# A change to a kernel

A Trainium2 kernel in Tile. Each change is traced through the code before it is run; then its result is given, and at the end why.

## The inputs

From the reference program:

~~~python
D_MODEL = 1024
BATCH = 1
SEQ = 1024
DEPTH = 2
MIX_WIDTH = D_MODEL
ATT_WIDTH = MIX_WIDTH // 2
FOURIER_WIDTH = MIX_WIDTH - ATT_WIDTH
N_HEADS = 8
HEAD_DIM = ATT_WIDTH // (2 * N_HEADS)
V_HEAD_DIM = 2 * HEAD_DIM
N_FGROUPS = 4
FGROUP_DIM = FOURIER_WIDTH // N_FGROUPS
IN_COLS = 3 * ATT_WIDTH + FOURIER_WIDTH
D_FF = ((8 * D_MODEL + 3 * 256 - 1) // (3 * 256)) * 256
Q_BLOCK = 128
LN_EPS = 1e-5
SUBLN_EPS = 1e-5
ALPHA = (2.0 * DEPTH) ** 0.25
BETA = (8.0 * DEPTH) ** -0.25
LAMBDA_STD = 0.1
kernel_name = 'hymba_diffattn_fnet_deepnorm_encoder'
_drawn_inputs = setup_inputs
def setup_inputs(seed: int = 0) -> dict:
    key = jax.random.key(seed)
    ks = jax.random.split(key, 16)
    f32 = jnp.float32
    nrm = lambda k, shape: jax.random.normal(k, shape, f32)
    return {
        'x': nrm(ks[0], (BATCH, SEQ, D_MODEL)),
        'ln_in_g': 1.0 + 0.01 * nrm(ks[1], (D_MODEL,)),
        'ln_in_b': 0.01 * nrm(ks[2], (D_MODEL,)),
        'w_in': nrm(ks[3], (DEPTH, D_MODEL, IN_COLS)) * D_MODEL ** -0.5,
        'lam_params': LAMBDA_STD * nrm(ks[4], (DEPTH, 4, HEAD_DIM)),
        'subln_g': 1.0 + 0.01 * nrm(ks[5], (DEPTH, V_HEAD_DIM)),
        'w_f': nrm(ks[6], (DEPTH, N_FGROUPS, FGROUP_DIM, FGROUP_DIM)) * FGROUP_DIM ** -0.5,
        'b_f': 0.01 * nrm(ks[7], (DEPTH, FOURIER_WIDTH)),
        'w_o': nrm(ks[8], (DEPTH, MIX_WIDTH, D_MODEL)) * (MIX_WIDTH ** -0.5 * BETA),
        'ln1_g': 1.0 + 0.01 * nrm(ks[9], (DEPTH, D_MODEL)),
        'ln1_b': 0.01 * nrm(ks[10], (DEPTH, D_MODEL)),
        'w_gu': nrm(ks[11], (DEPTH, D_MODEL, 2 * D_FF)) * D_MODEL ** -0.5,
        'w_down': nrm(ks[12], (DEPTH, D_FF, D_MODEL)) * (D_FF ** -0.5 * BETA),
        'ln2_g': 1.0 + 0.01 * nrm(ks[13], (DEPTH, D_MODEL)),
        'ln2_b': 0.01 * nrm(ks[14], (DEPTH, D_MODEL)),
    }
def setup_inputs(seed=0):
    import zlib
    import numpy as np
    out = dict(_drawn_inputs(seed))
    spreads = {}
    factors = {'ln_in_g': 4.741,
     'ln_in_b': 2.824,
     'lam_params': 4.736,
     'subln_g': 35.763,
     'b_f': 33.919,
     'ln1_g': 3.685,
     'ln1_b': 3.479,
     'ln2_g': 3.815,
     'ln2_b': 3.603}
    for name, (base, spread) in spreads.items():
        noise = np.random.default_rng([zlib.crc32(name.encode()), seed]).standard_normal(out[name].shape)
        drawn = base * np.exp(spread * noise) if base else spread * noise
        out[name] = __import__('jax').numpy.asarray(drawn.astype(out[name].dtype))
    for name, factor in factors.items():
        out[name] = (out[name] * factor).astype(out[name].dtype)
    return out
~~~

## The kernel

This version passes the check below. Parts that the changes do not touch are left out, as marked.

~~~python
import itertools
import math
from contextlib import ExitStack, nullcontext
import numpy as np
import concourse.bass as bass
import concourse.tile as tile
from concourse import mybir
from concourse.masks import make_identity
from concourse._compat import with_exitstack
F32 = mybir.dt.float32
F16 = mybir.dt.float16
F32R = mybir.dt.float32r
AF = mybir.ActivationFunctionType
ALU = mybir.AluOpType
AX = mybir.AxisListType
P = 128
S = 1024
D = 1024
DEPTH = 2
NT = S // P
ND = D // P
ATT = 512
NH = 8
HD = 32
VD = 64
NG = 4
DFF = 2816
NF = DFF // P
QW = 2
TILES = [4, 5, 6, 7, 0, 1, 2, 3]
HOLD = 5
PRE = 4, 3
OFF = [(5, 4), (5, 4), (5, 4), (4, 3)]
GROUPS = [1] + [2] * 9 + [3]
FIRST, LAST = GROUPS[0], NF - GROUPS[-1]
UNITS1 = [0, 0, 1, 2, 1, 2, 2, 0, 2, 2, 2, 2, 0, 0]
UNITS = [2] * 14
LAG = 3
LASTU = [2] * 14 + [0] * 7
EA, EB = False, True
PLAN = {("3", 0): ["L2"], ("3", 1): ["R2"],
# ... lines 42 to 47 left out
AHEAD = {("3", i) for i in range(4)}
LOOK = 4
ALPHA = (2.0 * DEPTH) ** 0.25
EPS = 1e-5
LAM_INIT = [0.8 - 0.6 * math.exp(-0.3 * l) for l in range(DEPTH)]
BIG = 3.0e38
def f32(t):
    return t.bitcast(F32)
@with_exitstack
def encoder(ctx: ExitStack, tc: tile.TileContext, x, ln_in_g, ln_in_b, w_in, lam_params, subln_g,
            w_f, b_f, w_o, ln1_g, ln1_b, w_gu, w_down, ln2_g, ln2_b, dist_c, dft_c, grp_c, qsc_c, out):
    nc = tc.nc
    sb = ctx.enter_context(tc.tile_pool(name="sb", bufs=1))
    ps = ctx.enter_context(tc.tile_pool(name="ps", bufs=1, space=bass.MemoryType.PSUM))
    dr = ctx.enter_context(tc.tile_pool(name="dr", bufs=1, space=bass.MemoryType.DRAM))
    BUFS = {"v": 8, "stk": 4, "stq": 4, "aT": 6, "E": 6, "raw": 4, "w": 2, "st": 2, "su": 2, "on": 3, "dist": 1, "ot": 1}
    cnt = [0]
    def nm(s):
        cnt[0] += 1
        return f"{s}_{cnt[0]}"
    swap = [0]
    def blk(tag, shape=(P, 1024), dt=F32):
        if tag == "s":
            swap[0] ^= 1
            tag = ("su", "st")[swap[0]]
        return sb.tile(list(shape), dt, tag=tag, name=nm(tag), bufs=BUFS[tag])
    def small(shape, tag, bufs, dt=F32):
        return sb.tile(list(shape), dt, tag=tag, name=nm(tag), bufs=bufs)
    alt = [0]
    def bank(tag=None):
        if tag is None:
            alt[0] ^= 1
            tag = ("mm", "tr")[alt[0]]
        return ps.tile([P, 512], F32, tag=tag, name=nm(tag), bufs=2)
    def dbank():
        return ps.tile([P, 1024], F32, tag="S", name=nm("S"), bufs=2)
    def load(o, i):
        nc.sync.dma_start(out=o, in_=i)
    ident = sb.tile([P, P], F32, tag="ident", name="ident")
    make_identity(nc, ident)
    zero = sb.tile([P, 2], F32, tag="zero", name="zero")
    nc.gpsimd.memset(zero, 0.0)
    for shape, tag in (([P, 2, 6], "bst"), ([P, 4], "bmv")):
        nc.gpsimd.memset(small(shape, tag, 4), 0.0)
    mhalf = sb.tile([P, 1], F32, tag="mhalf", name="mhalf")
    nc.gpsimd.memset(mhalf, -0.5)
    qsc = sb.tile([P, NH // 2], F32, tag="qsc", name="qsc")
    load(qsc, qsc_c)
    bfT = sb.tile([P, DEPTH, NG], F32, tag="bfT", name="bfT")
    subg = sb.tile([P, DEPTH], F32, tag="subg", name="subg")
    nlam = sb.tile([P, DEPTH], F32, tag="nlam", name="nlam")
    lams = sb.tile([P, DEPTH, 2], F32, tag="lams", name="lams")
    hTh = sb.tile([P, ND, S], F32R, tag="hTh", name="hTh")
    hTl = sb.tile([P, ND, S], F32R, tag="hTl", name="hTl")
    h_dram = dr.tile([NT, P, D], F32, tag="h_dram", name="h_dram")
    u_dram = dr.tile([NG, P, S], F32, tag="u_dram", name="u_dram")
    a_dram = dr.tile([NH, P, ATT], F32, tag="a_dram", name="a_dram")
    def split(hi, lo, src, hi_eng, lo_eng):
        if hi_eng is nc.scalar:
            nc.scalar.copy(hi, src)
        else:
            hi_eng.tensor_copy(out=hi, in_=src)
        lo_eng.tensor_tensor(out=lo, in0=src, in1=f32(hi), op=ALU.subtract)
    def mm3(o, ah, al, bh, bl, start, stop, more=False):
        nc.tensor.matmul(o, ah, bh, start=start, stop=False, skip_group_check=more)
        nc.tensor.matmul(o, ah, bl, start=False, stop=False, skip_group_check=more)
        return nc.tensor.matmul(o, al, bh, start=False, stop=stop, skip_group_check=more)
    def load_params():
        lamp = blk("raw", (P, DEPTH, 4 * HD))
        lamm = blk("raw", (P, DEPTH, 2, HD))
        for l in range(DEPTH):
            load(bfT[:, l, :], b_f[l].rearrange("(g p) -> p g", p=P))
            for half in range(2):
                load(subg[half * VD:(half + 1) * VD, l:l + 1], subln_g[l].rearrange("(d o) -> d o", o=1))
            load(lamp[:, l, :], lam_params[l].rearrange("a d -> (a d)").partition_broadcast(P))
        lv = lamp.rearrange("p l (a b d) -> p l a b d", a=2, b=2)
        for l in range(DEPTH):
            nc.vector.tensor_tensor(out=lamm[:, l], in0=lv[:, l, :, 0, :], in1=lv[:, l, :, 1, :], op=ALU.mult)
            nc.vector.tensor_reduce(out=lams[:, l, :], in_=lamm[:, l], op=ALU.add, axis=AX.X)
            nc.scalar.activation(lams[:, l, :], lams[:, l, :], AF.Exp)
            nc.vector.tensor_tensor(out=nlam[:, l:l + 1], in0=lams[:, l, 1:2], in1=lams[:, l, 0:1], op=ALU.subtract)
            nc.vector.tensor_scalar_add(nlam[:, l:l + 1], nlam[:, l:l + 1], -LAM_INIT[l])
            nc.vector.tensor_scalar_mul(subg[:, l:l + 1], subg[:, l:l + 1], math.sqrt(VD) * (1.0 - LAM_INIT[l]))
    def load_dist(act=False):
        dist = blk("dist", (P, 2048), F16)
        for c in range(4):
            t = blk("raw", (P, 480))
            load(t, dist_c[:, c * 480:(c + 1) * 480])
            if act:
                nc.scalar.copy(dist[:, c * 480:(c + 1) * 480], t)
            else:
                nc.vector.tensor_copy(out=dist[:, c * 480:(c + 1) * 480], in_=t)
        return dist
    def load_ln(g, b):
        t = [blk("E"), blk("E")]
        load(t[0], g.partition_broadcast(P))
        load(t[1], b.partition_broadcast(P))
        return t
    def layer_norm(r, gb, eng=None, store=None):
        st = small([P, 2, 6], "bst", 4)
        for k in range(2):
            nc.vector.bn_stats(out=st[:, k, :], in_=r[:, k * 512:(k + 1) * 512])
        mv = small([P, 4], "bmv", 4)
        nc.vector.bn_aggr(out=mv[:, 0:2], in_=st)
        rs, nmr = mv[:, 2:3], mv[:, 3:4]
        nc.vector.tensor_scalar_add(rs, mv[:, 1:2], EPS)
        nc.gpsimd.tensor_tensor(out=rs, in0=rs, in1=mhalf, op=ALU.pow)
        nc.vector.tensor_scalar(out=nmr, in0=mv[:, 0:1], scalar1=rs, scalar2=-1.0, op0=ALU.mult, op1=ALU.mult)
        for c in [slice(0, D)] if store is None else [slice(0, D // 2), slice(D // 2, D)]:
            nc.scalar.activation(r[:, c], r[:, c], AF.Identity, bias=nmr, scale=rs)
            nc.vector.tensor_tensor(out=r[:, c], in0=r[:, c], in1=gb[0][:, c], op=ALU.mult)
            (eng or nc.gpsimd).tensor_tensor(out=r[:, c], in0=r[:, c], in1=gb[1][:, c], op=ALU.add)
            if store is not None:
                load(store[:, c], r[:, c])
    def transpose_in(r, i):
        for half in range(2):
            pt = bank("tr").rearrange("p (a b) -> p a b", a=4)
            for j in range(4):
                c = (half * 4 + j) * P
                nc.tensor.transpose(pt[:, j, :], r[:, c:c + P], ident)
            hi = hTh[:, half * 4:half * 4 + 4, i * P:(i + 1) * P]
            lo = hTl[:, half * 4:half * 4 + 4, i * P:(i + 1) * P]
            split(hi, lo, pt, nc.scalar, nc.vector)
    VH = 256
    def load_v(l):
        ts = []
        for k in range(4):
            t = blk("E", (P, 2, 2, VH), F32R)
            raw = blk("raw", (P, 2, VH))
            load(raw, w_in[l, k * 256:(k + 1) * 256, 2 * ATT:2 * ATT + VH].rearrange("(a p) c -> p a c", p=P))
            split(t[:, 0], t[:, 1], raw, nc.scalar, nc.vector if k % 2 and l == 0 else nc.gpsimd)
            ts.append(t)
        return ts
    def proj_v(i, ws):
        o = bank('mm')[:, 0:VH]
        sl = slice(i * P, (i + 1) * P)
        for dt in range(ND):
            w = ws[dt // 2]
            mm3(o, hTh[:, dt, sl], hTl[:, dt, sl], w[:, 0, dt % 2, :], w[:, 1, dt % 2, :], dt == 0, dt == ND - 1)
        t = blk("v", (P, 4, 4, VD), F32R)
        src = o.rearrange("p (a b d) -> p a b d", a=2, b=2)
        split(t[:, 0:2, 0::3, :], t[:, 0:2, 1:3, :], src, nc.scalar, nc.vector)
        return t
    def load_w128(l, c0, tag="w"):
        wh = blk(tag, (P, ND, P), F32R)
        wl = blk(tag, (P, ND, P), F32R)
        for part in range(2):
            raw = blk("raw", (P, 4, P))
            load(raw, w_in[l, part * 512:part * 512 + 512, c0:c0 + P].rearrange("(a p) c -> p a c", p=P))
            split(wh[:, part * 4:part * 4 + 4, :], wl[:, part * 4:part * 4 + 4, :], raw, nc.scalar, nc.gpsimd)
        return wh, wl
    def proj_t(wh, wl, half, o):
        sl = slice(half * 512, half * 512 + 512)
        for dt in range(ND):
            anchor[1] = mm3(o, wh[:, dt, :], wl[:, dt, :], hTh[:, dt, sl], hTl[:, dt, sl], dt == 0, dt == ND - 1)
            if dt < ND - 1:
                yield
    def proj_qk(l, pair, stacks):
        srcs = []
        parts = [(qk, half) for qk in range(2) for half in range(2)]
        if pair == 0:
            parts = [(qk, half) for half in ((1, 0) if l else (0, 1)) for qk in range(2)]
        ready = {}
        for n, (qk, half) in enumerate(parts):
            if qk not in ready:
                wh, wl = load_w128(l, qk * ATT + pair * P, "aT" if pair == 0 and qk else "w")
                ready[qk] = wh, wl, blk("s", (P, S), F32R), blk("s", (P, S), F32R)
            wh, wl, hi, lo = ready[qk]
            o = bank("mm")
            sl = slice(half * 512, half * 512 + 512)
            yield from proj_t(wh, wl, half, o)
            if qk == 0:
                sc = qsc[:, pair:pair + 1]
                nc.scalar.activation(hi[:, sl], o, AF.Copy, scale=sc)
                nc.vector.scalar_tensor_tensor(out=lo[:, sl], in0=o, scalar=sc, in1=f32(hi[:, sl]),
                                               op0=ALU.mult, op1=ALU.subtract)
            else:
                split(hi[:, sl], lo[:, sl], o, nc.scalar, nc.vector)
# ... lines 226 to 230 left out
        for c in range(4):
            for qk in range(2):
                t = blk(("stk", "stq")[qk], (P, S), F32R)
                for j in range(4):
                    load(f32(t[j * HD:(j + 1) * HD, :]), f32(srcs[qk][j][c * HD:(c + 1) * HD, :]))
                stacks[qk].append(t)
        yield
    def proj_vt(l, pair, vs):
        wh, wl = load_w128(l, 2 * ATT + pair * P)
        for half in range(2):
            o = bank("mm")
            yield from proj_t(wh, wl, half, o)
            t = blk("raw", (P, 512))
            nc.scalar.copy(t, o)
            yield
            pt = bank("mm").rearrange("p (a b d) -> p a b d", a=4, b=2)
            for j in range(4):
                nc.tensor.transpose(pt[:, j], t[:, j * P:(j + 1) * P], ident)
            for j in range(4):
                v = vs[half * 4 + j]
                split(v[:, pair, 0::3, :], v[:, pair, 1:3, :], pt[:, j], nc.scalar, nc.vector)
    def proj_u(l, g):
        wh, wl = load_w128(l, 3 * ATT + g * P)
        o = bank("mm")
        yield from proj_t(wh, wl, 0, o)
        um = blk("raw", (P, 512))
        nc.scalar.copy(um, o)
        yield
        o = bank("mm")
        yield from proj_t(wh, wl, 1, o)
        up = blk("on", (P, 512))
        nc.vector.tensor_tensor(out=up, in0=o, in1=um, op=ALU.add)
        nc.vector.scalar_tensor_tensor(out=um, in0=o, scalar=-1.0, in1=um, op0=ALU.mult, op1=ALU.add)
        yield
        def tt(o, a, b, op):
            nc.gpsimd.tensor_tensor(out=o, in0=a, in1=b, op=op)
        def one(o, a):
            nc.gpsimd.tensor_copy(out=o, in_=a)
        add, sub = ALU.add, ALU.subtract
        f = blk("raw", (P, 512))
        tt(f[:, 1:256], um[:, 1:256], um[:, 257:512][:, ::-1], sub)
        one(f[:, 0:1], um[:, 0:1])
        tt(f[:, 256:511], um[:, 1:256], um[:, 257:512][:, ::-1], add)
        one(f[:, 511:512], um[:, 256:257])
        load(u_dram[g][:, 0:512], f)
        f = um
        tt(f[:, 256:512], up[:, 0:256], up[:, 256:512], add)
        v = up[:, 0:256]
        tt(v, v, up[:, 256:512], sub)
        tt(f[:, 1:128], v[:, 1:128], v[:, 129:256][:, ::-1], sub)
        one(f[:, 0:1], v[:, 0:1])
        tt(f[:, 128:255], v[:, 1:128], v[:, 129:256][:, ::-1], add)
        one(f[:, 255:256], v[:, 128:129])
        load(u_dram[g][:, 512:1024], f)
        yield
    anchor = [None, None]
    def step(gen):
        with tc.issue_after(anchor[0].ins):
            next(gen, None)
    def scores(blk_, c):
        h, qt, stacks = blk_["h"], blk_["qt"], blk_["stacks"]
        qs, ks = stacks[0][(h % 2) * 2 + c], stacks[1][(h % 2) * 2 + c]
        s = dbank()
        for half in range(2):
            anchor[0] = nc.tensor.matmul(s[:, half * 512:half * 512 + 512], qs[:, qt * P:qt * P + P],
                                         ks[:, half * 512:half * 512 + 512], start=True, stop=True)
        blk_["s"].append(s)
    def bias_min(blk_, c):
        h, qt, s = blk_["h"], blk_["qt"], blk_["s"][c]
        mn = small([P, 1], "mn", 8)
        e = blk("E")
        nc.vector.tensor_tensor_reduce(
            out=e, in0=s, in1=blk_["dist"][:, 896 - P * qt:896 - P * qt + S], op0=ALU.add, op1=ALU.min,
            scale=2.0 ** -(h + 1), scalar=BIG, accum_out=mn)
        blk_["mn"].append(mn)
        blk_["e"].append(e)
    def expo(blk_, c):
        if c == 0:
            blk_["z"] = small([P, 2], "z", 8)
        e = blk_["e"][c]
        nc.scalar.activation(e, e, AF.Exp, bias=blk_["mn"][c], scale=-1.0, accum_out=blk_["z"][:, c:c + 1])
    def combine(blk_):
        z, es, n = blk_["z"], blk_["e"], blk_["n"]
        rho = small([P, 1], "rho", 6)
        nc.vector.reciprocal(rho, z[:, 1:2])
        nc.vector.tensor_scalar(out=rho, in0=rho, scalar1=z[:, 0:1], scalar2=nlam[:, blk_["l"]:blk_["l"] + 1],
                                op0=ALU.mult, op1=ALU.mult)
        z2 = blk_["head"]["z2"][:, blk_["qt"]:blk_["qt"] + 1]
        nc.gpsimd.tensor_tensor(out=z2, in0=z[:, 0:1], in1=z[:, 0:1], op=ALU.mult)
        if n % OFF[n // 16][0] < OFF[n // 16][1]:
            nc.gpsimd.tensor_scalar(out=es[1], in0=es[1], scalar1=rho, scalar2=1.0, op0=ALU.mult, op1=ALU.mult)
            nc.gpsimd.tensor_tensor(out=es[0], in0=es[0], in1=es[1], op=ALU.add)
        else:
            nc.vector.scalar_tensor_tensor(out=es[0], in0=es[1], scalar=rho, in1=es[0], op0=ALU.mult, op1=ALU.add)
    def transpose_a(blk_, kh):
        pt = bank("tr").rearrange("p (a b) -> p a b", a=4)
        for j in range(4):
            c0 = (kh * 4 + j) * P
            anchor[0] = nc.tensor.transpose(pt[:, j, :], blk_["e"][0][:, c0:c0 + P], ident)
        blk_["pt"].append(pt)
    def evac_hi(blk_, kh):
        grp, qq = blk_["grp"], blk_["n"] % QW
        if qq == 0:
            grp["aT"].append([blk("aT", (P, 4, QW * P), F32R) for _ in range(2)])
        nc.scalar.copy(grp["aT"][kh][0][:, :, qq * P:qq * P + P], blk_["pt"][kh])
    def evac_lo(blk_, kh):
        qs = slice((blk_["n"] % QW) * P, (blk_["n"] % QW) * P + P)
        hi, lo = blk_["grp"]["aT"][kh]
        nc.vector.tensor_tensor(out=lo[:, :, qs], in0=blk_["pt"][kh], in1=f32(hi[:, :, qs]), op=ALU.subtract)
    def attn_v(blk_, kh):
        grp, h = blk_["grp"], blk_["h"]
        if kh == 0:
            grp["o"] = bank("mm")
        o = grp["o"][:, :QW * P]
        for kt in range(kh * 4, kh * 4 + 4):
            vt = blk_["vs"][kt].rearrange("p a b d -> p (a b d)")[:, h * P:(h + 1) * P]
            for part in range(2):
                nc.tensor.matmul(o, vt, grp["aT"][kh][part][:, kt % 4, :], start=(kt == 0 and part == 0),
                                 stop=(kt == NT - 1 and part == 1))
    def evac_o(blk_):
        grp = blk_["grp"]
        grp["ot"] = blk_["ot"][:, (blk_["n"] // QW) % 2, :]
        nc.scalar.copy(grp["ot"], grp["o"][:, :QW * P])
    def transpose_o(blk_):
        grp = blk_["grp"]
        grp["po"] = bank("mm").rearrange("p (a b) -> p a b", a=4)
        for qq in range(QW):
            nc.tensor.transpose(grp["po"][:, qq, :], grp["ot"][:, qq * P:qq * P + P], ident)
    def fold_o(blk_):
        pt, hd = blk_["grp"]["po"], blk_["head"]
        if "onat" not in hd:
            full = blk("on", (P, NT + 1, VD))
            hd["full"], hd["onat"] = full, full[:, 1:, :]
            if blk_["h"] == NH - 1:
                nc.gpsimd.memset(full[:, 0, :], 0.0)
        q0 = blk_["qt"] - (QW - 1)
        dst = hd["onat"][:, q0:q0 + QW, :]
        nc.scalar.copy(dst, pt[:, 0:QW, VD:2 * VD])
        nc.vector.tensor_tensor(out=dst, in0=pt[:, 0:QW, 0:VD], in1=dst, op=ALU.add)
    def norm_a(hd, q0, n):
        onat = hd["onat"][:, q0:q0 + n, :]
        sq = blk("on", (P, n, VD))
        nc.gpsimd.tensor_tensor(out=sq, in0=onat, in1=onat, op=ALU.mult)
        rs = small([P, n], "rs", 2)
        nc.vector.tensor_reduce(out=rs, in_=sq, op=ALU.add, axis=AX.X)
        nc.vector.scalar_tensor_tensor(out=rs, in0=hd["z2"][:, q0:q0 + n], scalar=EPS * VD, in1=rs, op0=ALU.mult,
                                       op1=ALU.add)
        nc.gpsimd.tensor_tensor(out=rs, in0=rs, in1=mhalf.broadcast_to([P, n]), op=ALU.pow)
        nc.gpsimd.tensor_tensor(out=onat, in0=onat, in1=rs.unsqueeze(2).broadcast_to([P, n, VD]), op=ALU.mult)
    def emit_half(l, h, hd, half):
        rows = slice((h % 2) * VD, (h % 2) * VD + VD)
        pt = bank("tr")
        for j in range(4):
            k = half * 4 + j
            if h % 2 == 0:
                nc.tensor.transpose(pt[rows, j * P:(j + 1) * P], hd["onat"][:, k, :], ident)
            else:
                win = hd["full"].rearrange("p k d -> p (k d)")[:, k * VD:(k + 2) * VD]
                nc.tensor.transpose(pt[:, j * P:(j + 1) * P], win, ident)
        g = subg[rows, l:l + 1]
        sl = slice(half * 512, half * 512 + 512)
        nc.scalar.activation(hTh[rows, h // 2, sl], pt[rows, :], AF.Copy, scale=g)
        nc.vector.scalar_tensor_tensor(out=hTl[rows, h // 2, sl], in0=pt[rows, :], scalar=g,
                                       in1=f32(hTh[rows, h // 2, sl]), op0=ALU.mult, op1=ALU.subtract)
    def reload(l, pair):
        g = subg[:, l:l + 1]
        for half in range(2):
# ... lines 398 to 408 left out
    def attention(l, vs, dist, first):
# ... lines 410 to 430 left out
        NB = len(blocks)
        def at(k, odd=False):
            return [blocks[k]] if 0 <= k < NB and (not odd or k % QW == QW - 1) else []
# ... lines 434 to 491 left out
        for h, hd, half in late:
# ... lines 493 to 496 left out
    def fourier(l):
# ... lines 498 to 508 left out
        def matrices():
            for j in range(3):
                o = bank("mm")
                nc.tensor.matmul(o, gt[:, j, :], wf.rearrange("p g d -> p (g d)"), start=True, stop=True)
                cs = slice((j % 2) * 512, (j % 2) * 512 + 512)
                split(hTh[:, 2 + j // 2, cs], hTl[:, 2 + j // 2, cs], o, nc.scalar, nc.vector)
                yield
        fold, spec, mids = {}, {}, {}
        def rows(g):
            lh, ll = [blk("s" if g % 2 else "w", (P, 8, P), F32R) for _ in range(2)]
            for half in range(2):
                f = blk("raw", (P, 512))
                load(f, u_dram[g][:, half * 512:half * 512 + 512])
                pt = bank("mm").rearrange("p (a b) -> p a b", a=4)
                for j in range(4):
                    nc.tensor.transpose(pt[:, j, :], f[:, j * P:(j + 1) * P], ident)
                hs_ = slice(half * 4, half * 4 + 4)
                split(lh[:, hs_, :], ll[:, hs_, :], pt, nc.scalar, nc.vector)
                yield
            fold[g] = lh, ll
        def columns(g):
            lh, ll = fold.pop(g)
            def dft(o, terms):
                for n, (k, c0, w) in enumerate(terms):
                    mm3(o, lh[:, k, :], ll[:, k, :], tab[0][:, c0:c0 + w], tab[1][:, c0:c0 + w], n == 0,
                        n == len(terms) - 1)
# ... lines 535 to 555 left out
        def mat(g, a, c0):
            return [t[:, a, c0 + g * P:c0 + (g + 1) * P] for t in (hTh, hTl)]
        def evac(g, view, src):
            dh, dl, bias = view(hTh[:, 4 + g, :]), view(hTl[:, 4 + g, :]), bfT[:, l, g:g + 1]
            nc.scalar.activation(dh, src, AF.Identity, bias=bias)
            nc.vector.scalar_tensor_tensor(out=dl, in0=src, scalar=bias, in1=f32(dh), op0=ALU.add, op1=ALU.subtract)
        def channels(g):
            fh, fl = spec.pop(g)
            A = mat(g, 2, 0)
            for rev in range(2):
                B = mat(g, 3, 0) if rev else mat(g, 2, 512)
# ... lines 567 to 581 left out
        for g in range(NG):
            A = mat(g, 2, 0)
# ... lines 584 to 587 left out
    def reloads(l):
        for pair in range(3):
            reload(l, pair)
            yield
# ... lines 592 to 594 left out
        gb = None
# ... lines 596 to 607 left out
        def part(i, o, ns):
            sl = slice(i * P, (i + 1) * P)
            for n in ns:
                e = order[n]
                for half in range(2):
                    cs = slice(half * 512, half * 512 + 512)
                    mm3(o[:, cs], hTh[:, e, sl], hTl[:, e, sl], ws[n][0][:, cs], ws[n][1][:, cs], n == 0, n == ND - 1)
                yield
        def close(i, o):
            r = blk("v")
            load(r, h_dram[i])
            nc.vector.scalar_tensor_tensor(out=r, in0=r, scalar=ALPHA, in1=o, op0=ALU.mult, op1=ALU.add)
            layer_norm(r, gb, nc.vector if i >= NT - 2 else None)
            hs.append(r)
            if i == 3:
                up.prepare()
            if i >= 2:
                up.operands(i - 2)
# ... lines 626 to 649 left out
    H = 512
    T0, T1 = slice(0, H), slice(H, 2 * H)
    K0, K1 = slice(0, 4), slice(4, 8)
    ORDER = [2, 4, 5, 3, 6, 1, 7]
    LEFT = {1: ("00", "11", ALU.add), 2: ("01", "11", ALU.add), 3: ("00", None, None), 4: ("11", None, None),
            5: ("00", "10", ALU.add), 6: ("01", "00", ALU.subtract), 7: ("10", "11", ALU.subtract)}
    SUMS = {1: [("g0", 1), ("u1", 1)], 2: [("u0", 1), ("u1", -1)], 3: [("g1", 1), ("u1", 1)],
            4: [("g0", 1), ("u0", 1)], 5: [("g0", -1), ("g1", 1)], 6: [("u1", 1)], 7: [("g0", 1)]}
    class Up:
        def __init__(self, l, hs):
            self.l, self.hs = l, hs
            self.raw, self.left, self.open = {}, {}, set()
        def operand(self, src, hi, lo):
            pt = bank().rearrange("p (a b) -> p a b", a=4)
            for j in range(4):
                nc.tensor.transpose(pt[:, j, :], src[:, j * P:(j + 1) * P], ident)
            split(hi, lo, pt, nc.scalar, nc.vector)
        def prepare(self):
            t = blk("dist", (P, 2, H))
            self.temp, self.wraw = t[:, 0].rearrange("p (a b) -> p a b", a=4), [t[:, 1], blk("ot", (P, H))]
            self.load(0)
            for m in ORDER[:2]:
                self.produce(0, m, "aT")
            names = [(6, "E"), (6, "E"), (1, "aT"), (1, "aT"), (7, "E"), (7, "aT")]
            self.cross = {1: [], 6: [], 7: []}
            for m, tag in names:
                self.cross[m].append([blk(tag, (P, 2, H), F32R) for _ in range(2)])
        def begin(self):
            t = blk("su"), blk("su")
            self.sum = {"g0": t[0][:, T0], "u0": t[0][:, T1], "g1": t[1][:, T0], "u1": t[1][:, T1]}
        def right(self, m, kt):
            if m in self.cross:
                t = self.cross[m][kt // 2]
                return t[0][:, kt % 2, :], t[1][:, kt % 2, :]
            k, c = {2: (kt, T0), 4: (4 + kt, T0), 5: (4 + kt, T1), 3: (kt, T1)}[m]
            return hTh[:, k, c], hTl[:, k, c]
        def operands(self, i):
            r, sl = self.hs[i], slice(i * P, (i + 1) * P)
            first, second = (T0, T1) if i < 4 else (T1, T0)
            kf, ks = (K0, K1) if i < 4 else (K1, K0)
            self.operand(r[:, first], hTh[:, kf, sl], hTl[:, kf, sl])
            t = blk("raw", (P, H))
            nc.gpsimd.tensor_tensor(out=t, in0=r[:, second], in1=r[:, first], op=ALU.subtract)
            self.operand(t, hTh[:, ks, sl], hTl[:, ks, sl])
            if i < 4:
                return
            self.sums(i, ((6, T0, T0), (1, T0, T1)))
        def sums(self, i, what):
            r, q, cs = self.hs[i], self.hs[i - 4], slice((i - 4) * P, (i - 3) * P)
            for m, a, b in what:
                t = blk("raw" if m != 1 else "on", (P, H))
                (nc.vector if m == 1 else nc.gpsimd).tensor_tensor(out=t, in0=q[:, a], in1=r[:, b], op=ALU.add)
                pt = bank().rearrange("p (a b) -> p a b", a=4)
                for j in range(4):
                    nc.tensor.transpose(pt[:, j, :], t[:, j * P:(j + 1) * P], ident)
                for k in range(2):
                    hi, lo = self.cross[m][k]
                    split(hi[:, :, cs], lo[:, :, cs], pt[:, 2 * k:2 * k + 2, :], nc.scalar, nc.vector)
        def load(self, j):
            for name, tag in (("01", "on"), ("11", "raw"), ("00", "raw"), ("10", "on")):
                k, c = int(name[0]), int(name[1])
                t = blk(tag, (P, 4, P))
                c0 = c * DFF + j * P
                load(t, w_gu[self.l, k * H:k * H + H, c0:c0 + P].rearrange("(a p) c -> p a c", p=P))
                self.raw[j, name] = t
        def produce(self, j, m, tag="stk"):
            a, b, op = LEFT[m]
            t = blk(tag, (P, 2, 4, P), F32R)
            src = self.raw[j, a]
            if b is not None:
                if m in (2, 5):
                    src = self.temp
                nc.gpsimd.tensor_tensor(out=src, in0=self.raw[j, a], in1=self.raw[j, b], op=op)
            split(t[:, 0], t[:, 1], src, nc.scalar, nc.gpsimd)
            self.left[j, m] = t
        def product(self, j, m, acts):
            o = bank()
            t = self.left.pop((j, m))
            for kt in range(4):
                bh, bl = self.right(m, kt)
                anchor[0] = mm3(o, t[:, 0, kt, :], t[:, 1, kt, :], bh, bl, kt == 0, kt == 3)
            for name, sign in SUMS[m]:
                dst = self.sum[name]
                if name not in self.open:
                    self.open.add(name)
                    nc.scalar.activation(dst, o, AF.Copy, scale=float(sign))
                else:
                    nc.vector.tensor_tensor(out=dst, in0=dst, in1=o, op=ALU.add if sign > 0 else ALU.subtract)
            if m == 3:
                nc.scalar.activation(self.sum["g1"], self.sum["g1"], AF.Silu)
# ... lines 740 to 742 left out
            if m not in (1, 7):
                return
            c, x = (T1, "1") if m == 1 else (T0, "0")
            g, u = self.sum["g" + x], self.sum["u" + x]
            if FIRST <= j <= LAST:
                nc.vector.tensor_tensor(out=self.place(j, x), in0=u, in1=g, op=ALU.mult)
                return
            if m == 1:
                tag = "stq" if j else "st"
                acts[j] = blk(tag, (P, S), F32R), blk(tag, (P, S), F32R)
            nc.vector.tensor_tensor(out=u, in0=u, in1=g, op=ALU.mult)
            split(acts[j][0][:, c], acts[j][1][:, c], u, nc.scalar, nc.vector)
        def raws(self):
            q = [blk("stq") for _ in range(4)]
            self.A = [q[0][:, T0], q[1][:, T0], q[2][:, T0], q[3][:, T0], q[3][:, T1]]
            self.B = {"12": q[0][:, T1], "T": q[1][:, T1], "11": q[2][:, T1], "21": self.wraw[0], "22": self.wraw[1]}
        def slot(self, n, name):
            return self.A[(["11", "22", "21", "12", "S"].index(name) - n) % 5]
        def place(self, j, x):
            n, c = (j - FIRST) // 2, (j - FIRST) % 2
            return self.slot(n, str(int(x) + 1) + str(2 - c))
    CHAIN = [("2", "11"), ("1", "11"), ("6", "12"), ("7", "22"), ("4", "21"), ("5", "22"), ("3", "12")]
    def down7(l, hs, up, pairs):
        B = up.B
        def fetch(n, name):
            if n < len(pairs):
                j, c = pairs[n] + 2 - int(name[0]), int(name[1]) - 1
                load(B[name], w_down[l, j * P:(j + 1) * P, c * H:c * H + H])
        def comb(o, a, b, op, eng=None):
            (eng or nc.gpsimd).tensor_tensor(out=o, in0=a, in1=b, op=op)
        add, sub = ALU.add, ALU.subtract
        operands = {}
        LEFT7 = {"1": "11", "6": "11", "7": "21", "4": "22", "5": "S", "3": "12", "2": "12"}
        RIGHT7 = {"1": "11", "6": "T", "7": "12", "4": "T", "5": "11", "3": "22", "2": "21"}
        DONE7 = {"7": "12", "5": "11", "3": "22"}
        def left(n, p):
            t = blk("st", (P, 2, H), F32R)
            split(t[:, 0], t[:, 1], up.slot(n, LEFT7[p]), nc.scalar, nc.vector if EA else nc.gpsimd)
            operands[n, p, 0] = t
        def right(n, p):
            t = blk("w", (P, 2, H), F32R)
            split(t[:, 0], t[:, 1], B[RIGHT7[p]], nc.scalar, nc.vector if EB else nc.gpsimd)
            operands[n, p, 1] = t
            if p in DONE7:
                fetch(n + 1, DONE7[p])
        def sums(n, what):
            A = {k: up.slot(n, k) for k in ("11", "12", "21", "22", "S")}
            for name, eng in what:
                if name == "S1":
                    comb(A["S"], A["21"], A["22"], add, eng)
                if name == "S2":
                    comb(A["11"], A["S"], A["11"], sub, eng)
# ... lines 795 to 808 left out
        NEXT = {a[0]: b[0] for a, b in zip(CHAIN, CHAIN[1:] + CHAIN[:1])}
        def act(n, p, i):
            for op in PLAN.get((p, i), ()):
                m = n + 1 if (p, i) in AHEAD else n
                if m >= len(pairs):
                    continue
                if op[0] == "L":
                    left(m, op[1])
                elif op[0] == "R":
                    right(m, op[1])
                else:
                    sums(m, ((op[:2], nc.vector if op[2:] == "v" else nc.gpsimd),))
        for i in range(4):
            act(-1, "3", i)
        for t, (n, p, c) in enumerate(seq):
            for k, i in enumerate((0, 2, 1, 3)):
                if p in "152" and i % 2 == 0:
                    if i == 0:
                        os = []
                    os.append(dbank())
                at, bt = operands[n, p, 0], operands[n, p, 1]
                o = os[i // 2][:, (i % 2) * H:(i % 2) * H + H]
                sl = slice(i * P, (i + 1) * P)
                up.unit = mm3(o, at[:, 0, sl], at[:, 1, sl], bt[:, 0], bt[:, 1], p in "152", True, p not in "152")
                dst = hs[i + (4 if c[0] == "2" else 0)][:, T0 if c[1] == "1" else T1]
                nc.vector.tensor_tensor(out=dst, in0=o, in1=dst, op=ALU.add)
                act(n, p, k)
                yield
    def ffn(l, hs, up, finish, ahead):
        def load_down(group):
            wd = {}
            for half in range(2):
                for j in group:
                    t = blk("stk" if len(group) == 3 and (half or j == group[2]) else "w", (P, 2, H), F32R)
                    raw = up.wraw[len(wd) % 2]
                    load(raw, w_down[l, j * P:(j + 1) * P, half * H:half * H + H])
                    split(t[:, 0], t[:, 1], raw, nc.scalar, nc.vector if half == 0 else nc.gpsimd)
                    wd[j, half] = t
            return wd
        def down(group, wd, first, order):
            last = None
            for u, (i, half) in enumerate(order):
                sl = slice(i * P, (i + 1) * P)
                cs = slice(half * H, half * H + H)
                tail = l == DEPTH - 1 and not first
                if u % 2 == 0 and not tail:
                    pair = dbank()
                o = bank() if tail else pair[:, (u % 2) * H:(u % 2) * H + H]
                for n, j in enumerate(group):
                    w = wd[j, half]
                    with tc.issue_after(last.ins) if last and tail else nullcontext():
                        last = mm3(o, acts[j][0][:, sl], acts[j][1][:, sl], w[:, 0], w[:, 1], n == 0,
                                   n == len(group) - 1)
                if first:
                    nc.vector.scalar_tensor_tensor(out=hs[i][:, cs], in0=hs[i][:, cs], scalar=ALPHA, in1=o,
                                                   op0=ALU.mult, op1=ALU.add)
                else:
                    nc.vector.tensor_tensor(out=hs[i][:, cs], in0=o, in1=hs[i][:, cs], op=ALU.add)
                yield i, half
        seq = [(j, m) for j in range(NF) for m in ORDER]
        made = 2
        j, acts = 0, {}
        up.raws()
        up.unit, lagged = None, []
        for n, size in enumerate(GROUPS):
            if n == 1:
                units = down([0], wd, True, [(i, half) for half in range(2) for i in range(NT)])
            elif n == 2:
                units = down7(l, hs, up, list(range(FIRST, LAST, 2)))
            for k in range(size * len(ORDER)):
                jj, m = seq[(j * len(ORDER)) + k]
                pos = j * len(ORDER) + k
                if m == ORDER[2] and jj + 1 < NF:
                    up.load(jj + 1)
                while made < len(seq) and made < pos + LOOK:
                    up.produce(*seq[made])
                    made += 1
                if pos > 1:
                    prev = lagged[-LAG] if len(lagged) >= LAG else None
                    with tc.issue_after(prev.ins) if prev else nullcontext():
                        up.product(jj, m, acts)
                for _ in range(0 if n == 0 else UNITS1[k] if n == 1 else (UNITS if size == 2 else LASTU)[k]):
                    step(units)
                lagged.append(up.unit)
                if size == 3 and k == 14:
                    acts[LAST] = blk("st", (P, S), F32R), blk("st", (P, S), F32R)
                    for x, c in (("1", T1), ("0", T0)):
                        split(acts[LAST][0][:, c], acts[LAST][1][:, c], up.place(LAST, x), nc.scalar, nc.vector)
            if n == 0:
                wd = load_down([0])
                for name in ("11", "12", "21", "22"):
                    r0, c0 = (FIRST + 2 - int(name[0])) * P, (int(name[1]) - 1) * H
                    load(up.B[name], w_down[l, r0:r0 + P, c0:c0 + H])
            j += size
        done = list(range(LAST, NF))
        wd = load_down(done)
        gb, extra = ahead()
        for i, half in down(done, wd, False, [(i, half) for i in TILES for half in range(2)]):
            if half:
                finish(i, hs[i], gb)
        return extra
    def enter(i, r):
        load(h_dram[i], r)
        transpose_in(r, i)
    rs = [blk("v") for _ in range(NT)]
    for i in range(NT):
        load(rs[i], x[i * P:(i + 1) * P, :])
        if i == 0:
            gb = load_ln(ln_in_g, ln_in_b)
        if i == 2:
            wv = load_v(0)
    for i in range(NT):
        layer_norm(rs[i], gb)
        enter(i, rs[i])
    load_params()
    dist = load_dist()
    for l in range(DEPTH):
        order = TILES if l else list(range(NT))
        vs = {i: proj_v(i, wv) for i in order[:PRE[l]]}
        stacks = [[], []]
        gen = proj_qk(l, 0, stacks)
        for _ in range(2):
            for x_ in gen:
                if x_ == "part":
                    break
        vs.update({i: proj_v(i, wv) for i in order[PRE[l]:HOLD]})
        for _ in gen:
            pass
        with tc.issue_after(anchor[1].ins):
            vs.update({i: proj_v(i, wv) for i in order[HOLD:]})
        hs, up = attention(l, vs, dist, stacks)
        def finish(i, r, gb, l=l, hs=hs):
            dst = out[i * P:(i + 1) * P, :] if l == DEPTH - 1 else h_dram[i]
            layer_norm(r, gb, nc.vector if i in ((2, 3) if l < DEPTH - 1 else (1, 2, 3)) else None, dst if i == TILES[-1] else None)
            if i != TILES[-1]:
                load(dst, r)
            if l == DEPTH - 1:
                return
            n = TILES.index(i)
            for k in TILES[n - 2:n - 1] if n < NT - 1 else TILES[n - 2:]:
                transpose_in(hs[k], k)
        def ahead(l=l):
            gb = load_ln(ln2_g[l], ln2_b[l])
            return gb, (load_v(l + 1), load_dist(True)) if l + 1 < DEPTH else (None, None)
        wv, dist = ffn(l, hs, up, finish, ahead)
def _tables():
    p = np.arange(P)[:, None]
    xx = np.arange(1920)[None, :]
    dist = np.abs(p - (xx - 896)).astype(np.float32)
    def cs(fn, ns, ss):
        a = (np.asarray(ns, np.int64)[:, None] * np.asarray(ss, np.int64)[None, :]) % S
        return fn(2.0 * np.pi * a / S)
    def tiles(t):
        return [t[i:i + P] for i in range(0, len(t), P)]
    r2, r4 = np.arange(256), np.arange(P)
    ee = np.concatenate([cs(np.cos, r2, 4 * r4), cs(np.sin, r2, 4 * r4)], axis=1)
    ee[:, P] = np.where(r2 % 2, -1.0, 1.0)
    dft = np.concatenate(
        tiles(cs(np.cos, r2, 2 * r2 + 1)) + tiles(cs(np.sin, r2 + 1, 2 * r2 + 1))
        + [cs(np.cos, r4, 4 * r4 + 2), cs(np.sin, r4 + 1, 4 * r4 + 2)] + tiles(ee), axis=1).astype(np.float32)
    c = np.arange(P, dtype=np.int64)
    a = 2.0 * np.pi * ((c[:, None] * c[None, :]) % P) / P
    sc = 1.0 / math.sqrt(P * S)
    grp = np.concatenate([np.cos(a) * sc, -np.sin(a) * sc, np.sin(a) * sc], axis=1).astype(np.float32)
    head = np.arange(P)[:, None] // VD + 2 * np.arange(NH // 2)[None, :]
    qsc = (-(HD ** -0.5) * 2.0 ** (head + 1)).astype(np.float32)
    return {"dist_c": dist, "dft_c": dft, "grp_c": grp, "qsc_c": qsc}
_INS = ["x", "ln_in_g", "ln_in_b", "w_in", "lam_params", "subln_g", "w_f", "b_f", "w_o", "ln1_g", "ln1_b",
        "w_gu", "w_down", "ln2_g", "ln2_b"]
def kernel(**inputs):
    import concourse.bacc as bacc
    from concourse.bass_utils import run_bass_kernel_spmd
    nc = bacc.Bacc("TRN2", target_bir_lowering=False, num_devices=1, dynamic_dma_scratch_size=1024)
    arrays, args = {}, []
    for name in _INS:
# ... lines 984 to 987 left out
        args.append(nc.dram_tensor(f"in_{name}", a.shape, mybir.dt.from_np(a.dtype), kind="ExternalInput").ap())
    for name, a in _tables().items():
        arrays[f"in_{name}"] = a
        args.append(nc.dram_tensor(f"in_{name}", a.shape, mybir.dt.from_np(a.dtype), kind="ExternalInput").ap())
    args.append(nc.dram_tensor("out_0", (S, D), F32, kind="ExternalOutput").ap())
    with tile.TileContext(nc, schedule_with_timeline_sim=True) as tc:
        encoder(tc, *args)
    r = run_bass_kernel_spmd(nc, [arrays], core_ids=[0])
    return np.ascontiguousarray(r.results[0]["out_0"]).reshape(1, S, D)
~~~

## The check

Each version is built for the chip and then run in the instruction-level simulator with its race detector on. The run must end, and the outputs must be finite and agree with the reference within bounds. A version can fail by a data race, a semaphore race, a deadlock, NaN or inf, wrong values, a read of memory that it has not written, or a refusal by the build. The simulator fills memory that was never written with NaN and refuses most reads of bytes that still belong to an earlier tile. Tile gives a tile its slot at its first write; tiles of one tag take their slots in the order in which the code first writes them, while other ready work may be reordered; a deadlock over slots is found when the kernel is built. The race detector takes semaphore waits and drains, with what follows from them, as order. Queue order serves between TensorE's matmuls and transposes, except in the row-tile case below; on another engine it does not order a compute instruction's write after an earlier compute instruction's read, whatever the distance. It also counts as data races, when nothing orders them, two engines on one PSUM bank and 32-partition quadrant, reads included; two matmuls from different row tiles of one tiling mode into one bank and quadrant; and two Pool instructions in which different Q7 cores both read or both write the same 16 partitions, the cores being counted from each operand's start partition. A wait on an engine's compute instruction covers its earlier compute instructions. Most reads of SBUF or PSUM bytes last written under another tensor's name are refused, padding included.

## Change 1, to the kernel above

~~~diff
--- before.py
+++ after.py
@@ -92,7 +92,6 @@
     mhalf = sb.tile([P, 1], F32, tag="mhalf", name="mhalf")
     nc.gpsimd.memset(mhalf, -0.5)
     qsc = sb.tile([P, NH // 2], F32, tag="qsc", name="qsc")
-    load(qsc, qsc_c)
     bfT = sb.tile([P, DEPTH, NG], F32, tag="bfT", name="bfT")
     subg = sb.tile([P, DEPTH], F32, tag="subg", name="subg")
     nlam = sb.tile([P, DEPTH], F32, tag="nlam", name="nlam")
@@ -116,9 +115,6 @@
         lamp = blk("raw", (P, DEPTH, 4 * HD))
         lamm = blk("raw", (P, DEPTH, 2, HD))
         for l in range(DEPTH):
-            load(bfT[:, l, :], b_f[l].rearrange("(g p) -> p g", p=P))
-            for half in range(2):
-                load(subg[half * VD:(half + 1) * VD, l:l + 1], subln_g[l].rearrange("(d o) -> d o", o=1))
             load(lamp[:, l, :], lam_params[l].rearrange("a d -> (a d)").partition_broadcast(P))
         lv = lamp.rearrange("p l (a b d) -> p l a b d", a=2, b=2)
         for l in range(DEPTH):
@@ -127,7 +123,6 @@
             nc.scalar.activation(lams[:, l, :], lams[:, l, :], AF.Exp)
             nc.vector.tensor_tensor(out=nlam[:, l:l + 1], in0=lams[:, l, 1:2], in1=lams[:, l, 0:1], op=ALU.subtract)
             nc.vector.tensor_scalar_add(nlam[:, l:l + 1], nlam[:, l:l + 1], -LAM_INIT[l])
-            nc.vector.tensor_scalar_mul(subg[:, l:l + 1], subg[:, l:l + 1], math.sqrt(VD) * (1.0 - LAM_INIT[l]))
     def load_dist(act=False):
         dist = blk("dist", (P, 2048), F16)
         for c in range(4):
@@ -159,6 +154,57 @@
             (eng or nc.gpsimd).tensor_tensor(out=r[:, c], in0=r[:, c], in1=gb[1][:, c], op=ALU.add)
             if store is not None:
                 load(store[:, c], r[:, c])
+    NR = 3 * ND + DEPTH
+    def load_rows():
+        t = blk("on", (P, P))
+        for j, v in enumerate((ln_in_g, ln_in_b)):
+            load(t[j * ND:j * ND + ND, :], v.rearrange("(j p) -> j p", p=P))
+        load(t[2 * ND:3 * ND, :], b_f.rearrange("l (g p) -> (l g) p", p=P))
+        for half in range(2):
+            load(t[3 * ND:NR, half * VD:(half + 1) * VD], subln_g)
+        return t
+    def spread_ln(t):
+        pt = bank("tr")
+        nc.tensor.transpose(pt[:, 0:NR], t[0:NR, :], ident[0:NR, 0:NR])
+        cols = blk("on", (P, NR))
+        nc.scalar.copy(cols, pt[:, 0:NR])
+        ob, og = dbank(), dbank()
+        for k, o in ((0, og), (1, ob)):
+            w = blk("stq", (P, ND, P))
+            col = cols[:, k * ND:k * ND + ND].unsqueeze(2).broadcast_to([P, ND, P])
+            if k:
+                nc.gpsimd.tensor_copy(out=w, in_=col)
+            else:
+                nc.scalar.copy(w, col)
+            for j in range(ND):
+                nc.tensor.transpose(o[:, j * P:(j + 1) * P], w[:, j, :], ident)
+        b = blk("E")
+        nc.scalar.copy(b, ob)
+        nc.gpsimd.tensor_copy(out=bfT.rearrange("p l g -> p (l g)"), in_=cols[:, 2 * ND:3 * ND])
+        for l in range(DEPTH):
+            nc.gpsimd.tensor_scalar(out=subg[:, l:l + 1], in0=cols[:, 3 * ND + l:3 * ND + l + 1],
+                                    scalar1=math.sqrt(VD) * (1.0 - LAM_INIT[l]), scalar2=1.0, op0=ALU.mult,
+                                    op1=ALU.mult)
+        return og, b
+    turn = [None]
+    def enter_norm(r, gb, i):
+        st = small([P, 2, 6], "bst", 4)
+        with tc.issue_after(turn[0].ins) if turn[0] else nullcontext():
+            for k in range(2):
+                nc.vector.bn_stats(out=st[:, k, :], in_=r[:, k * 512:(k + 1) * 512])
+        mv = small([P, 4], "bmv", 4)
+        nc.vector.bn_aggr(out=mv[:, 0:2], in_=st)
+        rs = mv[:, 2:3]
+        nc.vector.tensor_scalar_add(rs, mv[:, 1:2], EPS)
+        nc.gpsimd.tensor_tensor(out=rs, in0=rs, in1=mhalf, op=ALU.pow)
+        for k, c in enumerate([slice(0, D // 2), slice(D // 2, D)] if i < 2 else [slice(0, D)]):
+            turn[0] = nc.vector.scalar_tensor_tensor(out=r[:, c], in0=r[:, c], scalar=mv[:, 0:1], in1=gb[0][:, c],
+                                                     op0=ALU.subtract, op1=ALU.mult)
+            nc.scalar.activation(r[:, c], r[:, c], AF.Copy, scale=rs)
+            if i == 0 or i == 1 and k:
+                turn[0] = nc.vector.tensor_tensor(out=r[:, c], in0=r[:, c], in1=gb[1][:, c], op=ALU.add)
+            else:
+                nc.gpsimd.tensor_tensor(out=r[:, c], in0=r[:, c], in1=gb[1][:, c], op=ALU.add)
     def transpose_in(r, i):
         for half in range(2):
             pt = bank("tr").rearrange("p (a b) -> p a b", a=4)
@@ -912,16 +958,18 @@
         transpose_in(r, i)
     rs = [blk("v") for _ in range(NT)]
     for i in range(NT):
-        load(rs[i], x[i * P:(i + 1) * P, :])
         if i == 0:
-            gb = load_ln(ln_in_g, ln_in_b)
-        if i == 2:
+            rows_ = load_rows()
+            for c in (slice(0, D // 2), slice(D // 2, D)):
+                load(rs[i][:, c], x[i * P:(i + 1) * P, c])
+            gb = spread_ln(rows_)
             wv = load_v(0)
+        else:
+            load(rs[i], x[i * P:(i + 1) * P, :])
+    load(qsc, qsc_c)
     for i in range(NT):
-        layer_norm(rs[i], gb)
+        enter_norm(rs[i], gb, i)
         enter(i, rs[i])
-    load_params()
-    dist = load_dist()
     for l in range(DEPTH):
         order = TILES if l else list(range(NT))
         vs = {i: proj_v(i, wv) for i in order[:PRE[l]]}
@@ -932,6 +980,9 @@
                 if x_ == "part":
                     break
         vs.update({i: proj_v(i, wv) for i in order[PRE[l]:HOLD]})
+        if l == 0:
+            load_params()
+            dist = load_dist(True)
         for _ in gen:
             pass
         with tc.issue_after(anchor[1].ins):
~~~

### Trace

1. Hunks, in order.
   - The early `load(qsc, qsc_c)` goes away.
   - `load_params` loses its DMAs to `bfT` and `subg` and the `subg` scaling.
   - New `load_rows` uses tag `on` and five DMAs.
   - New `spread_ln` uses one `tr` bank, `on`, two `S` tiles, two `stq` and one `E`, and writes `bfT` and `subg`.
   - New `enter_norm` uses `bst`, `bmv` and `issue_after`.
   - The entry loop reorders its loads, puts `load_v(0)` in trip 0, and loads `qsc` after the loop.
   - `load_params` and `load_dist(True)` move inside layer 0, after the HOLD projections.

2. Are all bytes that the first transpose reads written? ND=8, so `NR = 3*8+2 = 26`. Rows 0-7 take ln_in_g and rows 8-15 take ln_in_b. Rows 16-23 take b_f: shape (2,512) viewed as `(l g) p` gives 8 rows of 128. Rows 24-25 get subln_g (2,64) in columns 0-63 and again in 64-127. The read is `t[0:NR, :]`, 26x128, so it stays inside the written rows. Rows 26-127 are never read.

3. Is `nc.tensor.transpose(pt[:, 0:NR], t[0:NR, :], ident[0:NR, 0:NR])` legal? It has contraction 26, output 128x26, 104 bytes per partition in one bank, all fp32, starting at partition 0. It sits on row position 0. The next writer of that `tr` slot must wait for the release, which follows `nc.scalar.copy(cols, pt[:, 0:NR])`, so no neighbouring TensorE write relies on queue order across row tiles. `cols` is exactly 26 wide and all of it is written.

4. Do the broadcast values land right? `cols[p, j] = g[j*128+p]`. `w[m, j, q] = cols[m, k*8+j]` for all q. Transposing `w[:, j, :]` gives `o[q, j*128+m] = g[j*128+m]`. For j=0, 4 and 7 the column ranges are 0-127, 512-639 and 896-1023; none straddles the 512-column bank edge. k=0 goes to `og`, k=1 to `ob`, and the return is `og, b`, matching gb[0] as gain and gb[1] as bias. Each transpose overwrites its own columns and nothing accumulates, so cleared has_written bits do no harm.

5. PSUM space and slots: `mm` 2 banks, `tr` 2, `S` two tiles of 2 banks, 8 in total and unchanged. `og` is first written before `ob`, and both fit the two slots. `ob` frees after the scalar copy into `b`. `og` stays live until the last `scalar_tensor_tensor` of trip 7. Could something before that need a third `S` tile? `transpose_in` takes `tr`, `proj_v` takes `mm`, and `proj_t` is given `bank("mm")`. The printed `dbank()` callers come with scores or later, after all eight entries, and none of those entries depends on them. The slot wait therefore ends.

6. `bfT`: `cols[p, 16+l*4+g] = b_f[l, g*128+p]`, the same value as the removed DMA gave. `subg`: `cols[p, 24+l] = subln_g[l, p%64]`, and Pool multiplies by `sqrt(64)*(1-LAM_INIT[l])`, so the removed scaling is replaced once, not doubled. Both tiles are now wholly written in `spread_ln`, before their printed uses in `emit_half` and `evac`. The Pool operands are SBUF only; `cols` was evacuated first by ScalarE. All start at partition 0 with 128 partitions, so each Q7 core keeps its own partitions.

7. `enter_norm` arithmetic: `(r - mean) * g`, then `r * rs` by `AF.Copy, scale=rs`, then `+ b`, with rs=(var+EPS)^-0.5. That is algebraically the layer norm. Column 3 of `mv` is unwritten, and is it read? Only 0:1, 1:2 and 2:3 are used here; `layer_norm` writes column 3 before using it, so no NaN enters.

8. Operand rules for `scalar_tensor_tensor(... scalar=mv[:, 0:1], in1=gb[0][:, c] ...)`: one tensor in PSUM and one in SBUF, and a pointer scalar in SBUF. The Trainium skill allows VectorE at most one PSUM tensor input, so this is legal. For i≥2 the read spans 1024 columns, two banks; the skill states that TRN2 can read multiple PSUM banks with one instruction. Pool reads `gb[1]`, the SBUF copy `b`, never `og`. ScalarE never touches the `og` banks, and TensorE has finished them by the tile dependence.

9. Does `turn` form a cycle? In trip 0 it is None. Trip 0 ends with the second half's vector add; trip 1's `bn_stats` go behind that; trip 1 ends with the k=1 add. From trip 2 `turn[0]` is the one `scalar_tensor_tensor`, and trip 7 follows trip 6's. Each edge points to an earlier vector instruction whose inputs (x, `og`, `mv`, and for trips 0 and 1 also `b`) do not depend on the later trip. No cycle is formed. The NoSync edges supply no data ordering, but Tile tracks the data dependences on `r` and `mv` itself.

10. SBUF slots. `E`: `b` plus four `load_v` tiles, 5 of 6. `stq`: 2 of 4. `on`: 2 of 3. `v`: eight x tiles in eight slots, with `proj_v` waiting for rs[0] to be stored and transposed, neither of which needs `proj_v`. None of the new tiles exceeds its tag's existing size: `on` already holds 9*64 floats and `stq` 1024 floats.

11. Moved `load_params`: it takes two `raw` tiles, then four for `load_dist`, with four buffers. `lamp` is released after the multiplies into `lamm`, `lamm` after the reductions, so the third and fourth dist pieces get slots. Does the suspended `gen` hold a `raw`? `load_w128` consumes its raw pieces at once by `split`, so none is held by the printed part. Part of `proj_qk` is left out and cannot be settled; the visible `for _ in gen: pass` follows with all raw users able to finish.

12. Who reads the moved values early? `qsc` is read in `proj_qk`, and its DMA precedes that in the code. `nlam` is read in `combine` and `dist` in `bias_min`, both in attention, after the move. `dist` columns 0-1919 are written by ScalarE; the widest read, qt=0, ends at 896+1024=1920. At l=1 `load_dist(True)` still comes from `ahead`; the `if l == 0` guard avoids overwriting it.

13. Weighing: no fault found. The riskiest new access is the long-lived PSUM tile `og`, read by VectorE in eight trips while TensorE writes other banks; it closes with `bank("tr")` in `transpose_in` and the two-slot `S` pool, whose reuse waits for the last read. Remaining doubt lies in the builder's acceptance of the 26-row transpose and in the omitted `proj_qk` lines. The forecast is that the version passes.

Verdict before the run: it passes the check (chance of passing: 88 in 100).

### Result

The version passed the check.

## Why change 1 passed

A near version read memory that it had not written, or went out of bounds:

~~~text
RuntimeError: Attempt to read data for sbuf tensor qsc_76 (id: 11) accessed memory that's uninitialized
~~~

From that version to this one:

~~~diff
--- before.py
+++ after.py
@@ -115,5 +115,4 @@
         lamp = blk("raw", (P, DEPTH, 4 * HD))
         lamm = blk("raw", (P, DEPTH, 2, HD))
-        load(qsc, qsc_c)
         for l in range(DEPTH):
             load(lamp[:, l, :], lam_params[l].rearrange("a d -> (a d)").partition_broadcast(P))
@@ -968,4 +967,5 @@
         else:
             load(rs[i], x[i * P:(i + 1) * P, :])
+    load(qsc, qsc_c)
     for i in range(NT):
         enter_norm(rs[i], gb, i)
~~~

The layer-0 order is the tight place. `gen = proj_qk(l, 0, stacks)` is advanced in the `range(2)` loop before the `if l == 0:` block calls `load_params()`. For l=0 and pair 0 the parts begin with `(0, 0)`. Its query evacuation takes `sc = qsc[:, pair:pair + 1]` as the scale of `nc.scalar.activation(hi[:, sl], o, AF.Copy, scale=sc)` and as the scalar of the vector instruction after it. `qsc` therefore has to be written in the code before `gen` first runs.

In this version `load(qsc, qsc_c)` stands after the x-load loop and ahead of `enter_norm`, so Tile sees write then read and makes the readers wait.

The near version had that load inside `load_params()`, reached only after those reads. Tile takes dependences from the order in which the code issues accesses, so the DMA became a later write behind the read, and the read met bytes never written: "sbuf tensor qsc_76 ... uninitialized". The message names the tensor, not the instruction. The `AF.Copy` activation or its vector partner is the likely reader.

`bfT`, `subg`, `nlam` and `dist` come early enough for their printed readers, which run in the attention and fourier stages.

On a chip. No chip run of this version is shown, and a pass in the simulator leaves that open.

The trace in hindsight. The forecast was right. Step 12 decided it: "`qsc` is read in `proj_qk`, and its DMA precedes that in the code". That is true, but the step does not show how narrow the margin is: `gen` runs before `load_params()`, so a load inside `load_params()` comes too late, while the line after the x-load loop comes in time. Step 13 put the greatest risk in `og` instead; step 5's slots and step 8's operands close that one. The pass settles for the checker the doubt about the 26-row transpose and the omitted `proj_qk` lines. Step 11 rested on those lines for its `raw` slots.

To carry over. When parameter loads are moved behind a generator that is advanced in pieces, find the first piece that reads each loaded tile and check that its load is issued in the code before that piece, not merely before the generator ends.
